# A change to a kernel

A Trainium2 kernel in raw Bass. Each change is traced through the code before it is run; then its result is given, and at the end why.

## The inputs

From the reference program:

~~~python
D_MODEL = 1024
BATCH = 1
SEQ = 256
DEPTH = 2
NORM_EPS = 1e-6
ROPE_THETA = 10000.0
Q_BLOCK = 128
A_HEADS = 8
A_HEAD_DIM = 64
IDX_HEADS = 8
IDX_DIM = 64
DSA_TOPK_MAX = 256
B_HEADS = 8
B_HEAD_DIM = 64
MOBA_BLOCK = 256
MOBA_TOPK = 3
MOBA_Q_CHUNK = 16
EVEN_COLS = (A_HEADS * A_HEAD_DIM,
             A_HEAD_DIM,
             A_HEAD_DIM,
             IDX_HEADS * IDX_DIM,
             IDX_DIM,
             IDX_HEADS,
             B_HEADS * B_HEAD_DIM,
             B_HEADS * B_HEAD_DIM,
             B_HEADS * B_HEAD_DIM)
EVEN_IN_COLS = int(sum(EVEN_COLS))
EVEN_SPLITS = tuple(int(c) for c in np.cumsum(EVEN_COLS)[:-1])
EVEN_OUT_COLS = A_HEADS * A_HEAD_DIM + B_HEADS * B_HEAD_DIM
C_HEADS = 16
C_NOPE = 64
C_ROPE = 32
C_V = 64
C_Q_RANK = 768
C_KV_RANK = 256
C_IN_COLS = C_Q_RANK + C_KV_RANK + C_ROPE
PEER_HEADS = 8
PEER_NKEYS = 128
PEER_N_EXPERTS = PEER_NKEYS * PEER_NKEYS
PEER_QDIM = 256
PEER_TOPK_HALF = 16
PEER_TOPK = 16
PEER_CHUNK = 128
def setup_inputs(seed=0):
    out = dict(first_inputs(seed))
    for name, value in second_inputs(seed + 1).items():
        if name != "x":
            out[name + "_2"] = value
    return out
def setup_inputs(seed=0):
    import zlib
    import numpy as np
    out = dict(_drawn_inputs(seed))
    spreads = {}
    factors = {'ffn_norm': 8.0,
     'mla_q_norm': 8.0,
     'mla_kv_norm': 7.363,
     'lambda_k1_2': 26.528,
     'lambda_q2_2': 2.801,
     'lambda_k2_2': 3.693,
     'diff_norm_g_2': 2.895}
    for name, (base, spread) in spreads.items():
        noise = np.random.default_rng([zlib.crc32(name.encode()), seed]).standard_normal(out[name].shape)
        drawn = base * np.exp(spread * noise) if base else spread * noise
        out[name] = __import__('jax').numpy.asarray(drawn.astype(out[name].dtype))
    for name, factor in factors.items():
        out[name] = (out[name] * factor).astype(out[name].dtype)
    return out
~~~

## The kernel

This version passes the check below. Parts that the changes do not touch are left out, as marked.

~~~python
from contextlib import ExitStack
import numpy as np
import concourse.bass as bass
from concourse import mybir
ALU = mybir.AluOpType
ACT = mybir.ActivationFunctionType
F32R = mybir.dt.float32r
F32 = mybir.dt.float32
I32 = mybir.dt.int32
U32 = mybir.dt.uint32
AX = mybir.AxisListType
P = 128
SEQ = 256
TILES = SEQ // P
D = 1024
DC = D // P
# ... lines 17 to 21 left out
RING = 8
DIAGS = 4
HD = 64
QA, KA, VA, IQ, IK, IW, QB, KB, VB = (int(c) for c in np.cumsum([0, 512, 64, 64, 512, 64, 8, 512, 512]))
EVEN_COLS = VB + 512
# ... lines 27 to 53 left out
def in_blocks(w, per, wide):
    rows, cols = w.shape
    chunks = w.reshape(rows // P, P, cols)
    return np.concatenate([chunks[k:k + per, :, n:n + wide].transpose(1, 0, 2).reshape(-1)
                           for n in range(0, cols, wide) for k in range(0, rows // P, per)])
class Banks:
    def __init__(self, views, full, free):
        self.views, self.full, self.free, self.n = views, full, free, 0
    def take(self):
        b, use = self.n % len(self.views), self.n // len(self.views)
        self.n += 1
        return Unit(self, b, use)
class Unit:
    def __init__(self, banks, b, use):
        self.ap, self.b, self.use = banks.views[b], b, use
        self.full, self.free = banks.full[b], banks.free[b]
    def wait_free(self, pe):
        if self.use:
            pe.wait_ge(self.free, self.use)
    def wait_full(self, eng):
        eng.wait_ge(self.full, self.use + 1)
    def wait_emptied(self, eng):
        eng.wait_ge(self.free, self.use + 1)
    def full_at(self):
        return self.full, self.use + 1
class Signal:
    def __init__(self, sem):
        self.sem, self.n = sem, 0
    def plan(self, k=1):
        self.n += k
        return self.n
class Chain:
    def __init__(self, eng, sem):
        self.eng, self.sem, self.n = eng, sem, 0
# ... lines 88 to 96 left out
def build(nc, a, out):
    with ExitStack() as ctx:
        def sb(name, shape, dt=F32):
            return ctx.enter_context(nc.sbuf_tensor("sb_" + name, shape, dt))
        def sem(name):
            return ctx.enter_context(nc.semaphore(name))
        psum = [ctx.enter_context(nc.psum_tensor(f"bank{i}", [P, 512], F32)) for i in range(2)]
        ps_scores = ctx.enter_context(nc.psum_tensor("ps_scores", [P, 4, SEQ], F32))
        ps_turn = [ctx.enter_context(nc.psum_tensor(f"ps_turn{i}", [P, 512], F32)) for i in range(2)]
        ps_acc = ctx.enter_context(nc.psum_tensor("ps_acc", [P, D], F32))
        x = sb("x", [P, TILES, D])
        h = sb("h", [P, TILES, D])
        mixed = sb("mixed", [P, TILES, 1056])
# ... lines 110 to 112 left out
        with ExitStack() as first_use:
            hT, work = (first_use.enter_context(nc.sbuf_tensor("sb_" + name, [P, n], F32))
                        for name, n in (("hT", DC * SEQ), ("work", 26880)))
        hT_r, work_r = (sb(name, [P, n], F32R) for name, n in (("hT_r", DC * SEQ), ("work_r", 26880)))
        hT = hT[:, :].rearrange("p (c s) -> p c s", c=DC)
# ... lines 118 to 124 left out
        ident = sb("ident", [P, P])
# ... lines 126 to 136 left out
        w_used = Signal(sem("w_used"))
        gain_landed = Signal(sem("gain_landed"))
        gain_used = Signal(sem("gain_used"))
        x_landed = [sem(f"x_landed{t}") for t in range(TILES)]
        consts_landed = sem("consts_landed")
        pool_made = sem("pool_made")
        pool_step = sem("pool_step")
        dve_step = sem("dve_step")
        act_step = sem("act_step")
        done = {e: sem(f"stage_done_{e}") for e in ("pe", "act", "dve")}
        var_ready = Signal(sem("var_ready"))
        root_ready = Signal(sem("root_ready"))
# ... lines 149 to 154 stand in the diff
        row_landed = [sem(f"row_landed{i}") for i in range(RING)]
        dot_ready = sem("dot_ready")
        diag_ready = sem("diag_ready")
        weight_ready = sem("weight_ready")
        slot_free = [sem(f"slot_free{i}") for i in range(RING)]
        hi_made = Signal(sem("hi_made"))
        lo_made = Signal(sem("lo_made"))
        turned_hi = Signal(sem("turned_hi"))
        squared = Signal(sem("squared"))
        out_landed = sem("out_landed")
# ... lines 165 to 167 left out
        turns = Banks([b[:, :] for b in ps_turn], *pair)
        pair = [sem(f"spare_full{i}") for i in range(2)], [sem(f"spare_free{i}") for i in range(2)]
        spare_banks = Banks([ps_acc[:, 0:512], ps_acc[:, 512:1024]], *pair)
        scores = Banks([ps_scores[:, :, :]], [sem("scores_full")], [sem("scores_free")])
        pair = [sem(f"two_scores_full{i}") for i in range(2)], [sem(f"two_scores_free{i}") for i in range(2)]
        two_scores = Banks([ps_scores[:, :, :], ps_acc[:, :].rearrange("p (n s) -> p n s", n=4)], *pair)
# ... lines 174 to 184 left out
        def point(us, filled="dve"):
# ... lines 186 to 197 left out
        def stage(pe=None, act=None, dve=None, points=(), us=1.0):
            stages.append({"pe": pe, "act": act, "dve": dve, "points": points, "after": point(us)})
# ... lines 200 to 221 left out
        kept_landed = [sem(f"kept_landed{i}") for i in range(RING)]
# ... lines 223 to 226 left out
        def kept_flat(r):
            _, chunks, cols = kept[r]
            return work[:, r * SLOT:r * SLOT + chunks * cols]
        def slot_ap(n):
            if isinstance(n, tuple):
                return kept_flat(n[1]).rearrange("p (c n) -> p c n", c=kept[n[1]][1])
            _, chunks, cols = stream[n]
# ... lines 234 to 239 left out
        def slot_flat(n):
            _, chunks, cols = stream[n]
# ... lines 242 to 246 left out
        def norm(src, dst, width, g, tiles=range(TILES)):
            act, dve, p, _ = norm_parts(src, dst, width, g, tiles)
            stage(act=act, dve=dve, points=[p], us=5.0)
        def norm_parts(src, dst, width, g, tiles):
            gains.append((g, width))
            number = len(gains)
# ... lines 253 to 278 left out
            def act(e):
                load_table(e, ACT.Sqrt)
                e.wait_ge(var_ready.sem, v_value)
                e.activation(root, var, ACT.Sqrt).then_inc(root_ready.sem, 1)
                p("act", e)
                if number < len(gains):
                    e.wait_ge(gain_used.sem, number)
                    load_gain(e, number)
            return act, dve, p, (gain_used.sem, number)
# ... lines 288 to 290 left out
        def turn(blocks):
            plan = [(srcs, dst, turns.take()) for srcs, dst in blocks]
            points = [point(1.0) for _ in plan]
            def pe(e):
                for (srcs, dst, u), p in zip(plan, points):
                    w = dst.shape[0]
                    u.wait_free(e)
                    for i, s in enumerate(srcs):
                        last = e.transpose(u.ap[0:w, i * P:(i + 1) * P], s, ident[:, :])
                    last.then_inc(u.full, 1)
                    p("pe", e)
            def empty(e, b):
                for (srcs, dst, u), p in zip(plan, points):
                    if u.b == b:
                        u.wait_full(e)
                        w, n = dst.shape[0], len(srcs)
                        src = u.ap[0:w, 0:n * P].rearrange("p (n t) -> p n t", n=n)
                        copy = e.copy if b == 0 else e.tensor_copy
                        copy(dst, src).then_inc(u.free, 1)
                    p(("act", "dve")[b], e)
            stage(pe=pe, act=lambda e: empty(e, 0), dve=lambda e: empty(e, 1), points=points)
        def turn_wide(src, dst, chunks, tiles=range(TILES)):
            blocks = []
            for t in tiles:
                for c0 in range(0, chunks, 4):
                    n = min(4, chunks - c0)
# ... lines 317 to 334 stand in the diff
                    bn = min(512, wn - b0)
                    units = [products.take() for _ in tiles]
                    plan.append((slots, b0, bn, n0 + b0, units, b0 == blocks[-1]))
                for s, k0 in slots:
# ... lines 339 to 346 stand in the diff
                        slot_wait(e, s)
                        sl = slot_ap(s)
                        for t, u in zip(tiles, units):
                            for k in range(per):
                                last = e.matmul(u.ap[:, 0:bn], xT[:, k0 + k, t * P:(t + 1) * P],
                                                sl[:, k, b0:b0 + bn], start=k0 + k == 0, stop=k0 + k == chunks - 1)
                            if k0 + per == chunks:
# ... lines 354 to 371 stand in the diff
        splits = []
        split_back = {}
        place_user = {}
        def plan_split(s, chunks, c0, c1, place, k0=0):
            m = len(splits)
            splits.append((s, chunks, c0, c1, place, place_user.get(place), k0))
            place_user[place] = m
            hi_made.plan()
            given_back[s] = (lo_made.sem, lo_made.plan())
            return m
        def halves_of(m):
            _, chunks, c0, c1, place, _, _ = splits[m]
            n = chunks * (c1 - c0)
            half = places[place].shape[1] // 2
            return [places[place][:, i * half:i * half + n].rearrange("p (c n) -> p c n", c=chunks) for i in range(2)]
        def split_act(e, m):
            s, chunks, c0, c1, _, before, k0 = splits[m]
# ... lines 389 to 391 left out
            e.copy(halves_of(m)[0], slot_ap(s)[:, k0:k0 + chunks, c0:c1]).then_inc(hi_made.sem, 1)
        def split_dve(e, m):
            s, chunks, c0, c1, _, _, k0 = splits[m]
            e.wait_ge(hi_made.sem, m + 1)
            high, low = halves_of(m)
            e.tensor_tensor(low, slot_ap(s)[:, k0:k0 + chunks, c0:c1], high, ALU.subtract).then_inc(lo_made.sem, 1)
# ... lines 398 to 405 left out
        def chunk_of(pair, k, t=None):
            cols = slice(0, SEQ) if t is None else slice(t * P, (t + 1) * P)
            return [q[k // 4][:, k % 4, cols] for q in pair]
        def turn_split_parts(src, pair, order, whole=None):
            plan = [(t, q, turns.take(), turned_hi.plan()) for t, q in order]
            def pe(e, i):
                t, q, u, _ = plan[i]
                u.wait_free(e)
                for c in range(4 * q, 4 * q + 4):
                    last = e.transpose(u.ap[:, (c - 4 * q) * P:(c - 4 * q + 1) * P], src(t)[:, c * P:(c + 1) * P], ident[:, :])
                last.then_inc(u.full, 1)
            def act(e, i):
                t, q, u, _ = plan[i]
                u.wait_full(e)
                if whole is not None:
                    e.copy(whole[:, 4 * q:4 * q + 4, :], u.ap.rearrange("p (n t) -> p n t", n=4))
                e.copy(pair[0][q][:, :, t * P:(t + 1) * P], u.ap.rearrange("p (n t) -> p n t", n=4)
                       ).then_inc(turned_hi.sem, 1)
            def dve(e, i):
                t, q, u, made = plan[i]
                e.wait_ge(turned_hi.sem, made)
                e.tensor_tensor(pair[1][q][:, :, t * P:(t + 1) * P], u.ap.rearrange("p (n t) -> p n t", n=4),
                                pair[0][q][:, :, t * P:(t + 1) * P], ALU.subtract).then_inc(u.free, 1)
            return pe, act, dve, [u for _, _, u, _ in plan]
        def project_split(pair, w, chunks, cols, empty, engine, ring, ahead, ready):
            block = blocks_of(w, chunks, cols, 4, 512)
            plan, order, waiting, n_splits = [], [], None, 0
            for b, c0 in enumerate(range(0, cols, 512)):
                n = min(512, cols - c0)
                ms = []
                for k0 in range(0, chunks, 4):
# ... lines 437 to 440 left out
                    if waiting is not None:
                        order.append(("empty", waiting))
                        waiting = None
                units = [(products, spare_banks)[b % 2].take() for _ in range(TILES)]
# ... lines 445 to 449 left out
            order.append(("empty", waiting))
            def pe(e):
                for c0, n, ms, units in plan:
                    for u in units:
                        u.wait_free(e)
                    for i, m in enumerate(ms):
# ... lines 456 to 459 left out
                        for t, u in enumerate(units):
# ... lines 461 to 463 left out
                            if m == ms[-1]:
                                last.then_inc(u.full, 1)
                        if m != ms[-1]:
                            last.then_inc(w_used.sem, 1)
            def other(name):
                def run(e):
                    for what, i in order[ahead:]:
                        if what == "split":
                            (split_act if name == "act" else split_dve)(e, i)
                        elif name == engine:
                            c0, n, _, units = plan[i]
                            for t, u in enumerate(units):
                                u.wait_full(e)
# ... lines 477 to 483 stand in the diff
            n = heads * half
            flat_probs = probs[:, :, :, :].rearrange("p a b c -> p (a b c)")
            tmp = [flat_probs[:, i * n:(i + 1) * n].rearrange("p (a b) -> p a b", a=heads) for i in range(4)]
            def dve(e):
                link = chains["dve"]
                link.add(e.tensor_tensor(tmp[0], x1, c, ALU.mult))
                link.add(e.tensor_tensor(tmp[1], x2, s, ALU.mult))
# ... lines 491 to 497 stand in the diff
            def dve(e):
                for s, p in zip(steps, points):
                    s(e)
                    p("dve", e)
            stage(dve=dve, points=points)
        def attend(groups, maps_in=scores, beside=lambda n: None):
            plan = []
            apart = []
            one_bank = len(maps_in.views) == 1
# ... lines 507 to 531 left out
            def pe(e):
                def score(g):
# ... lines 534 to 536 left out
                    last.then_inc(g["s"].full, 1)
                def turn_probs(n, g):
                    e.wait_ge(probs_ready.sem, g["p"])
                    for c, u in enumerate(g["turns"]):
# ... lines 541 to 545 left out
                        last.then_inc(u.full, 1)
                def sum_values(n, g):
# ... lines 548 to 551 left out
                    for i in range(g["n_turned"]):
                        o = 0 if g["kind"] == "joint" else i
                        for c in range(g["chunks"]):
                            first = c == 0 and (i == 0 or g["kind"] != "joint")
# ... lines 556 to 558 left out
                    last.then_inc(u.full, 1)
# ... lines 560 to 573 left out
            def empty_turns(e, n, g):
                for c, u in enumerate(g["turns"]):
                    u.wait_full(e)
                    k = g["n_turned"]
                    e.copy(probsT[:, n % 2, c, 0:k, :], u.ap[:, 0:k * P].rearrange("p (n t) -> p n t", n=k)
                           ).then_inc(u.free, 1)
            def act(e):
# ... lines 581 to 583 left out
                for n, g in enumerate(plan):
# ... lines 585 to 588 left out
                    if g["kind"] == "stick":
# ... lines 590 to 593 left out
                        e.activation(az, az, ACT.Ln, bias=1.0).then_inc(from_act.sem, 1)
# ... lines 595 to 619 left out
            def dve(e):
                link = chains["dve"]
                def soften(n, g):
# ... lines 623 to 653 left out
                    e.wait_ge(g["s"].free, g["s"].use + 1)
# ... lines 655 to 660 left out
                def combine(n, g):
# ... lines 662 to 664 left out
                    e.wait_ge(from_act.sem, g["a2"])
# ... lines 666 to 674 left out
                def take_out(n, g):
# ... lines 676 to 681 left out
                    src = g["out"].ap[:, 0:k * HD].rearrange("p (n d) -> p n d", n=k)
# ... lines 683 to 692 left out
                    last.then_inc(g["out"].free, 1)
# ... lines 694 to 719 left out
        ang_v, sin_v = to_act.plan(), from_act.plan()
# ... lines 721 to 734 left out
        def angles_act(e):
            e.wait_ge(to_act.sem, ang_v)
            e.activation(sin[:, :, :], ang, ACT.Sin)
            e.activation(cos[:, :, :], turns_n, ACT.Sin).then_inc(from_act.sem, 1)
# ... lines 739 to 746 left out
        stage(pe=wait_pool_pe, act=load_root_table, dve=wait_x_dve)
        X = lambda t: x[:, t, :]
        H = lambda t: h[:, t, :]
# ... lines 750 to 752 left out
        def copy_to(buf):
            return lambda e, ps, t, c0, n: e.copy(buf[:, t, c0:c0 + n], ps)
        mixedT = per_query.rearrange("p (c s) -> p c s", s=SEQ)
        R_QA, R_KA, R_IQ, R_IK, R_QB, R_KB = 0, 512, 640, 1152, 1280, 1792
        proj = work[:, 16384:16384 + KB]
        index_qT = work[:, 18120:18632].rearrange("p (c s) -> p c s", s=P)
        keep_bias = work[:, 18632:18888]
        rank = work[:, 18888:19144]
        attn_qT = work[:, 19144:20168].rearrange("p (c s) -> p c s", s=P)
        key_T = work[:, 20480:22016].rearrange("p (c s) -> p c s", s=SEQ)
        values = work[:, 22016:23168].rearrange("p (t n) -> p t n", t=TILES)
        proj_kb = work[:, 23168:23680]
# ... lines 765 to 770 stand in the diff
                                (VB, EVEN_COLS, values[:, t, HD:])):
                f0, f1 = max(c0, s0), min(c0 + n, s1)
                if f0 < f1:
                    last = e.copy(dst[:, f0 - s0:f1 - s0], ps[:, f0 - c0:f1 - c0])
            return last
        def query(qT, i):
# ... lines 777 to 810 stand in the diff
                        s = iws[:, 4 * j + i:4 * j + i + 1]
                        if j == 0 and i == 0:
                            link(e.tensor_scalar(rk, src, s, None, ALU.mult))
                        elif i < 3:
                            link(e.scalar_tensor_tensor(rk, src, s, rk, ALU.mult, ALU.add))
                        else:
# ... lines 817 to 839 stand in the diff
            def pe(e):
                e.wait_ge(*made)
                for q, u in enumerate(units):
                    u.wait_free(e)
                    for i in range(4):
                        c = 4 * q + i
                        last = e.transpose(u.ap[:, i * P:(i + 1) * P], h[:, 1, c * P:(c + 1) * P], ident[:, :])
                    last.then_inc(u.full, 1)
                for u in units:
                    u.wait_emptied(e)
                project_pe(e)
            def act(e):
                for q, u in enumerate(units):
                    u.wait_full(e)
# ... lines 854 to 892 stand in the diff
                groups.append(dict(
                    kind="softmax", tile=t, scale=HD ** -0.5, bias=keep_bias[:, 0:P * (t + 1)],
                    maps=[(query(attn_qT, i), key(KEY_A, i, t)) for i in hs],
                    values=[lambda c: values[:, c, 0:HD]] * 4,
                    out_ap=mixed[:, t, 256 * j:256 * j + 256].rearrange("p (n d) -> p n d", d=HD)))
            for j in range(2):
                hs = range(4 * j, 4 * j + 4)
                groups.append(dict(
                    kind="softmax", tile=t, scale=HD ** -0.5, bias=of(causal, t),
                    maps=[(query(attn_qT, 8 + i), key(i // 2, i, t)) for i in hs],
                    values=[(lambda c, i=i: values[:, c, HD + i * HD:HD + (i + 1) * HD]) for i in hs],
# ... lines 904 to 923 left out
        keys_landed = Signal(sem("keys_landed"))
# ... lines 925 to 930 left out
        def route(layer, t, beside=None, halved=False):
# ... lines 932 to 944 left out
            other = beside() if beside else None
            e_in, e_out = to_act.plan(), from_act.plan()
            routed[layer, t] = [experts_ready.plan() for _ in lots]
            made = [point(7.0, "pe") for _ in range(4)] + [point(7.0, "pe")]
            ranked = [point(us) for us in [6.0] + 5 * [3.5] + [6.0] + 6 * [4.5]]
            def pe(e):
                def score(b):
# ... lines 952 to 958 left out
                    last.then_inc(u.full, 1)
                for b, (slots, u) in enumerate(plan):
# ... lines 961 to 969 left out
                    last.then_inc(u.full, 1)
# ... lines 971 to 978 left out
            def act(e):
                if other:
                    other["first_act"](e)
                def take_scores(b):
                    u = key_units[b]
                    u.wait_full(e)
                    e.copy(key_scores[:, 4 * b:4 * b + 4, :], u.ap.rearrange("p (n t) -> p n t", n=4)
                           ).then_inc(u.free, 1)
                for b, (_, u) in enumerate(plan):
                    u.wait_full(e)
                    e.copy(qT[:, 4 * b:4 * b + 4, :], u.ap.rearrange("p (n t) -> p n t", n=4)).then_inc(u.free, 1)
# ... lines 990 to 998 left out
                e.activation(share[:, t, :], share[:, t, :], ACT.Exp).then_inc(from_act.sem, 1)
            def dve(e):
# ... lines 1001 to 1029 left out
                def select(lot, ready):
# ... lines 1031 to 1048 left out
                    row, col = hi[:, picks], lo[:, picks]
# ... lines 1050 to 1099 left out
        def start_experts(layer, t):
            n0 = len(gathers) * P
# ... lines 1102 to 1118 left out
            def act(e, i):
                k = i - 1
                if 0 <= k < P:
# ... lines 1122 to 1127 left out
                    else:
                        link(scaled)
                        number = f["number"][k]
# ... lines 1131 to 1134 left out
            def pe(e, i):
                k = i - LAG
                if k >= 0 and f["adder"][k] == "pe":
                    n = n0 + k
                    number = f["number"][k]
                    e.wait_ge(row_landed[n % RING], 16 * (n // RING + 1))
                    e.wait_ge(diag_ready, number + 1)
                    for b in range(2):
                        last = e.matmul(ps_acc[:, b * 512:(b + 1) * 512], diag[:, number % DIAGS, :],
                                        ring[:, n % RING, D + b * 512:D + (b + 1) * 512],
                                        start=k == f["first_pe"], stop=k == f["last_pe"])
                    last.then_inc(slot_free[n % RING], 1)
# ... lines 1147 to 1185 left out
            def dve(e):
                link = chains["dve"]
                part("dve")(e)
                e.wait_ge(*freed(f["n0"] + f["last_pe"]))
                if f["last_dve"] is not None:
                    e.wait_ge(*freed(f["last_dve"]))
                for b in range(2):
                    link.add(e.tensor_tensor(x[:, t, b * 512:(b + 1) * 512], x[:, t, b * 512:(b + 1) * 512],
                                             ps_acc[:, b * 512:(b + 1) * 512], ALU.add))
                link.wait()
            stage(pe=part("pe"), act=part("act"), dve=dve)
        def feed_forward(layer, tiles, beside=None, halved=False):
# ... lines 1198 to 1300 left out
            def act(e):
                e.wait_ge(to_act.sem, l_in)
                e.activation(stat[:, 8:10], stat[:, 8:10], ACT.Exp).then_inc(from_act.sem, 1)
                p("act", e)
# ... lines 1305 to 1317 left out
        VALUES = ((S_V, 0), (D_V, 256), (F_V, 1024), (E_V, 1280))
# ... lines 1319 to 1362 left out
            def act(e):
                for b, slots, parts, p in plan:
                    for u, turned_cols, row_cols in parts:
                        u.wait_full(e)
                        at = 0
                        for _, n, width, to in turned_cols:
                            last = e.copy(to, u.ap[0:width, at:at + n * P].rearrange("p (n t) -> p n t", n=n))
                            at += n * P
                        for _, n, to in row_cols:
                            last = e.copy(to, u.ap[:, 0:n])
                        last.then_inc(u.free, 1)
                    p("act", e)
# ... lines 1375 to 1388 left out
            def act(e):
                link = chains["act"]
                e.wait_ge(to_act.sem, f_in)
                link(e.activation(f1, f1, ACT.Exp))
                e.activation(f1, f1, ACT.Ln, bias=1.0).then_inc(from_act.sem, 1)
# ... lines 1394 to 1429 left out
            def dve(e):
                for part, p in zip((first_dve, then_dve, last_dve), points):
                    part(e)
                    p("dve", e)
# ... lines 1434 to 1504 left out
            def act(e):
                for i, (b, n, slots, u, turned_before, unit, ms) in enumerate(plan):
                    split_ahead(e, split_act, i, 0)
                    u.wait_full(e)
                    e.copy(rows[:, 512 * b:512 * b + n], u.ap[:, 0:n]).then_inc(u.free, 1)
                    split_ahead(e, split_act, i, 1)
                    if i == 1:
                        forget_act(e)
# ... lines 1513 to 1554 left out
            def pe(e):
                u.wait_free(e)
                for s, k0 in slots:
                    slot_wait(e, s)
                    for k in range(4):
                        last = e.matmul(u.ap, hT[:, k0 + k, 0:P], slot_ap(s)[:, k, :], start=k0 + k == 0,
                                        stop=k0 + k == DC - 1)
                    if k0 == 0:
                        last.then_inc(w_used.sem, 1)
                last.then_inc(u.full, 1)
            def act(e):
                u.wait_full(e)
                e.copy(first_gates[:, b * 512:(b + 1) * 512], u.ap).then_inc(u.free, 1)
# ... lines 1568 to 1572 left out
            def pe(e):
                apart[0]["pe"](e)
                e.wait_ge(*parts[1][3])
                turn_pe(e, 0)
                turn_pe(e, 1)
                for g in apart[1:]:
                    g["pe"](e)
            def act(e):
                for norm_act, _, _, _ in parts:
                    norm_act(e)
                apart[0]["act"](e)
                turn_act(e, 0)
                turn_act(e, 1)
                for g in apart[1:]:
                    g["act"](e)
            def dve(e):
                for i, (_, norm_dve, _, made) in enumerate(parts):
                    norm_dve(e)
                    e.wait_ge(*made)
                turn_dve(e, 0)
                turn_dve(e, 1)
            stage(pe=pe, act=act, dve=dve)
        def attend_second(t, banks, tmp, bias, cum, beside=lambda n: None):
            w = P * (t + 1)
            def query(first, i):
                return queries_T[(i % 2) * HD:(i % 2) * HD + HD, first + i // 2, :]
# ... lines 1599 to 1656 left out
            def act(e):
                load_table(e, ACT.Sqrt)
                e.wait_ge(var_ready.sem, v_value)
                e.activation(root, var, ACT.Sqrt).then_inc(root_ready.sem, 1)
                p("act", e)
# ... lines 1662 to 1677 left out
        diff_act, diff_dve, diff_point, _ = diff_norm_parts(0)
        stage(act=diff_act, dve=diff_dve, points=[diff_point])
# ... lines 1680 to 1693 left out
            def pe(e):
                u = second_gates["unit"]
                u.wait_free(e)
                for s, k0 in zip(slots, (0, 4)):
                    slot_wait(e, s)
                    for k in range(k0, k0 + 4):
                        last = e.matmul(u.ap, whole[:, k, :], slot_ap(s)[:, k - k0, :], start=k == 0, stop=k == DC - 1)
                    last.then_inc(u.full if k0 else w_used.sem, 1)
# ... lines 1702 to 1711 left out
        diff_act, diff_dve, _, heads_made = diff_norm_parts(1)
        turn_pe, turn_act, turn_dve, turn_units = turn_split_parts(H, m_pair, [(0, 0), (0, 1), (1, 0), (1, 1)])
        plan = []
# ... lines 1715 to 1736 left out
        for k0 in (0, 4):
# ... lines 1738 to 1741 left out
        for k0, b, m in out_plan:
# ... lines 1743 to 1878 left out
        stage(pe=gate_pe, act=gate_act, dve=gate_dve)
        first_row = Signal(sem("first_row"))
        def norm_both(dst, g, pair=None):
# ... lines 1882 to 1890 left out
            def pe(e):
                for i in range(4):
                    e.wait_ge(row_sem[i], row_made[i])
                    turned_pe(e, i)
            def act(e):
                e.activation(squares[1], X(1), ACT.Square, scale=D ** -0.5, accum_out=stat[:, 1:2]).then_inc(from_act.sem, 1)
                e.wait_ge(var_ready.sem, v_value)
                e.activation(root, var, ACT.Sqrt).then_inc(root_ready.sem, 1)
                if pair:
                    for i in range(4):
                        turned_act(e, i)
                if number < len(gains):
                    e.wait_ge(gain_used.sem, number)
                    load_gain(e, number)
# ... lines 1905 to 2000 left out
        stage(pe=up_pe, act=up_act, dve=up_dve)
# ... lines 2002 to 2084 left out
    blocks = {n: in_blocks(got[n][0], *blocking(got[n].shape[1] // P)) for n in (
        "hyb_w_in", "hyb_w_out", "mla_w_in", "mla_w_uq", "mla_w_ukv", "mla_w_out", "w_out_2", "w_up_2", "w_down_2")}
# ... lines 2087 to 2111 left out
~~~

## The check

Each version is built for the chip and then run in the instruction-level simulator with its race detector on. The run must end, and the outputs must be finite and agree with the reference within bounds. A version can fail by a data race, a semaphore race, a deadlock, NaN or inf, wrong values, a read of memory that it has not written, or a refusal by the build. The simulator fills memory that was never written with NaN and refuses most reads of bytes that still belong to an earlier tile. The race detector takes semaphore waits and drains, with what follows from them, as order. Queue order serves between TensorE's matmuls and transposes, except in the row-tile case below; on another engine it does not order a compute instruction's write after an earlier compute instruction's read, whatever the distance. It also counts as data races, when nothing orders them, two engines on one PSUM bank and 32-partition quadrant, reads included; two matmuls from different row tiles of one tiling mode into one bank and quadrant; and two Pool instructions in which different Q7 cores both read or both write the same 16 partitions, the cores being counted from each operand's start partition. A wait on an engine's compute instruction covers its earlier compute instructions. Most reads of SBUF or PSUM bytes last written under another tensor's name are refused, padding included.

## Change 1, to the kernel above

~~~diff
--- before.py
+++ after.py
@@ -149,6 +149,7 @@
         maxes_ready = Signal(sem("maxes_ready"))
         probs_ready = Signal(sem("probs_ready"))
         relu_used = Signal(sem("relu_used"))
+        rotated = Signal(sem("rotated"))
         to_act = Signal(sem("to_act"))
         from_act = Signal(sem("from_act"))
         experts_ready = Signal(sem("experts_ready"))
@@ -317,18 +318,19 @@
                     blocks.append(([src(t)[:, c * P:(c + 1) * P] for c in range(c0, c0 + n)],
                                    dst[:, c0:c0 + n, t * P:(t + 1) * P]))
             turn(blocks)
-        def project(xT, w, chunks, cols, empty, engine, tiles=range(TILES), first=None):
-            pe, other, points, _ = project_parts(xT, w, chunks, cols, empty, engine, tiles, first)
+        def project(xT, w, chunks, cols, empty, engine, tiles=range(TILES)):
+            pe, other, points, _ = project_parts(xT, w, chunks, cols, empty, engine, tiles)
             stage(pe=pe, points=points, **{engine: other})
-        def project_parts(xT, w, chunks, cols, empty, engine, tiles, first=None, keeps=0):
+        def project_parts(xT, w, chunks, cols, empty, engine, tiles, keeps=0, order=None):
             per, wide = blocking(chunks)
             plan = []
             block = blocks_of(w, chunks, cols, per, wide)
-            for n0 in range(0, cols, wide):
+            for i, b in enumerate(order or range(-(-cols // wide))):
+                n0 = b * wide
                 wn = min(wide, cols - n0)
                 slots = []
                 for k in range(0, chunks, per):
-                    r = n0 // wide * (chunks // per) + k // per
+                    r = i * (chunks // per) + k // per
                     slots.append((keep(r, block(k, n0), per, wn) if r < keeps else weights(block(k, n0), per, wn), k))
                 blocks = range(0, wn, 512)
                 for b0 in blocks:
@@ -339,8 +341,8 @@
                     last_use = units[-1].full_at() if k0 + per == chunks else (w_used.sem, w_used.plan())
                     given_back[s] = last_use
             points = [point(len(tiles) * chunks * bn * 0.0017, "pe") for _, _, bn, _, _, _ in plan]
-            def pe(e):
-                for (slots, b0, bn, _, units, ends_slot), p in zip(plan, points):
+            def pe(e, between=None):
+                for i, ((slots, b0, bn, _, units, ends_slot), p) in enumerate(zip(plan, points)):
                     for u in units:
                         u.wait_free(e)
                     for s, k0 in slots:
@@ -354,18 +356,21 @@
                                 last.then_inc(u.full, 1)
                         if ends_slot and k0 + per < chunks:
                             last.then_inc(w_used.sem, 1)
+                        if between:
+                            between(e, i, k0 // per)
                     p("pe", e)
-            def other(e):
-                if first:
-                    first[engine](e)
-                for (_, _, bn, c0, units, _), p in zip(plan, points):
+            def other(e, between=None):
+                for i, ((_, _, bn, c0, units, _), p) in enumerate(zip(plan, points)):
                     for t, u in zip(tiles, units):
                         u.wait_full(e)
                         empty(e, u.ap[:, 0:bn], t, c0, bn).then_inc(u.free, 1)
+                    if between:
+                        between(e, i)
                     p(engine, e)
-            def emptied(e, col):
-                units = next(units for _, _, bn, c0, units, _ in plan if c0 + bn >= col)
-                units[-1].wait_emptied(e)
+            def emptied(e, first, last):
+                for _, _, bn, c0, units, _ in plan:
+                    if c0 < last and first < c0 + bn:
+                        units[-1].wait_emptied(e)
             return pe, other, points, emptied
         places = [work_r[:, 2 * SLOT * i:2 * SLOT * (i + 1)] for i in range(4)] + [
             work_r[:, 0:SLOT], work_r[:, 3 * SLOT:4 * SLOT], work_r[:, 3072:3072 + SLOT], work_r[:, 12804:12804 + SLOT]]
@@ -477,7 +482,7 @@
                                 empty(e, u.ap[:, 0:n], t, c0, n).then_inc(u.free, 1)
                 return run
             return pe, other("act"), other("dve"), [i for _, i in order[:ahead]]
-        def rotate(src, dst, heads, half, t, stride=1):
+        def rotate(src, dst, heads, half, t, stride=1, made=None):
             c = cos[:, t, 0:32:stride].unsqueeze(1).to_broadcast([P, heads, half])
             s = sin[:, t, 0:32:stride].unsqueeze(1).to_broadcast([P, heads, half])
             x1, x2 = src[:, :, 0, :], src[:, :, 1, :]
@@ -491,7 +496,12 @@
                 link.add(e.tensor_tensor(tmp[2], x1, s, ALU.mult))
                 link(e.tensor_tensor(tmp[3], x2, c, ALU.mult))
                 link.add(e.tensor_tensor(dst[:, :, 0, :], tmp[0], tmp[1], ALU.subtract))
-                link(e.tensor_tensor(dst[:, :, 1, :], tmp[2], tmp[3], ALU.add))
+                last = e.tensor_tensor(dst[:, :, 1, :], tmp[2], tmp[3], ALU.add)
+                if made:
+                    last.then_inc(rotated.sem, 1)
+                    e.wait_ge(rotated.sem, made)
+                else:
+                    link(last)
             return dve
         def dve_stage(steps):
             points = [point(3.0) for _ in steps]
@@ -765,6 +775,7 @@
         rot = work[:, 23680:25984]
         relu = work[:, 23680:24704].rearrange("p (a b) -> p a b", a=4)
         KEY_A, KEY_I = 4, 5
+        EVEN_ORDER = (1, 2, 0, 3, 4, 5)
         iws = stat[:, 56:64]
         def empty_even(e, ps, t, c0, n):
             for s0, s1, dst in ((VA, VA + HD, values[:, t, 0:HD]), (0, KB, proj), (KB, VB, proj_kb),
@@ -777,34 +788,30 @@
             return qT[(i % 2) * HD:(i % 2) * HD + HD, i // 2, :]
         def key(c, i, t):
             return key_T[(i % 2) * HD:(i % 2) * HD + HD, c, 0:(t + 1) * P]
-        def index(t):
+        def index_parts(t, units, relus, points=()):
             w = P * (t + 1)
             w_scale = 8 ** -0.5 * 64 ** -0.5
-            units = [scores.take() for _ in range(2)]
             used_values = [relu_used.plan() for _ in range(2)]
             rk = rank[:, 0:w]
-            points = [point(5.0) for _ in range(6)]
             def pe(e):
                 for j, u in enumerate(units):
                     u.wait_free(e)
+                    ap = u.ap if len(u.ap.shape) == 3 else u.ap.rearrange("p (a b) -> p a b", a=4)
                     for i in range(4):
-                        last = e.matmul(u.ap[:, (i % 2) * 2 + i // 2, 0:w], query(index_qT, 4 * j + i),
+                        last = e.matmul(ap[:, (i % 2) * 2 + i // 2, 0:w], query(index_qT, 4 * j + i),
                                         key(KEY_I, i, t), start=True, stop=True)
                     last.then_inc(u.full, 1)
-                for p in points:
-                    p("pe", e)
             def act(e):
-                for u, used in zip(units, used_values):
+                for u, used, relu in zip(units, used_values, relus):
+                    ap = u.ap if len(u.ap.shape) == 3 else u.ap.rearrange("p (a b) -> p a b", a=4)
                     u.wait_full(e)
-                    if used > 1:
+                    if used > 1 and relu is relus[0]:
                         e.wait_ge(relu_used.sem, used - 1)
-                    e.activation(relu[:, :, 0:w], u.ap[:, :, 0:w], ACT.Relu).then_inc(u.free, 1)
-                for p in points:
-                    p("act", e)
+                    e.activation(relu[:, :, 0:w], ap[:, :, 0:w], ACT.Relu).then_inc(u.free, 1)
             def dve(e):
                 link = chains["dve"]
                 link(e.tensor_scalar(iws, proj[:, IW:IW + 8], w_scale, None, ALU.mult))
-                for j, (u, used) in enumerate(zip(units, used_values)):
+                for j, (u, used, relu) in enumerate(zip(units, used_values, relus)):
                     u.wait_emptied(e)
                     for i in range(4):
                         src = relu[:, (i % 2) * 2 + i // 2, 0:w]
@@ -817,23 +824,103 @@
                             e.scalar_tensor_tensor(rk, src, s, rk, ALU.mult, ALU.add).then_inc(relu_used.sem, 1)
                             e.wait_ge(relu_used.sem, used)
                 link(e.tensor_tensor(rk, rk, of(causal, t), ALU.add))
-                points[0]("dve", e)
-                points[1]("dve", e)
+                for p in points[0:2]:
+                    p("dve", e)
                 m8 = stat[:, 48:56]
                 for n in range(DSA_KEEP // 8):
                     link(e.max(m8, rk))
                     link(e.match_replace(rk, m8, rk, TAKEN))
-                    if n % 2:
+                    if n % 2 and points:
                         points[2 + n // 2]("dve", e)
                 kb = keep_bias[:, 0:w]
                 link(e.tensor_scalar(kb, rk, TAKEN / 2, NEG, ALU.is_gt, ALU.mult))
                 link(e.tensor_tensor(kb, kb, of(causal, t), ALU.add))
-            stage(pe=pe, act=act, dve=dve, points=points)
+            return pe, act, dve
+        def index(t):
+            points = [point(5.0) for _ in range(6)]
+            score_pe, relu_act, rank_dve = index_parts(t, [scores.take() for _ in range(2)], [relu, relu], points)
+            def pe(e):
+                score_pe(e)
+                for p in points:
+                    p("pe", e)
+            def act(e):
+                relu_act(e)
+                for p in points:
+                    p("act", e)
+            stage(pe=pe, act=act, dve=rank_dve, points=points)
+        def first_projection(angles):
+            columns = (QA, KA), (KA, VA), (KA, VA), (IQ, IK), (IK, IW), (IK, IW), (QB, KB), (KB, VB)
+            R_QUERIES, R_KEYS, R_IQS, R_IKS, R_QBS, R_KBS = (rotated.n + n for n in (6, 2, 3, 5, 7, 8))
+            made = (6, 1, 2, 3, 4, 5, 7, 8)
+            base = rotated.n
+            steps = rotations(0, [base + n for n in made])
+            for _ in made:
+                rotated.plan()
+            project_pe, project_act, _, emptied = project_parts(hT, a["hyb_w_in"], DC, EVEN_COLS, empty_even, "act",
+                                                                [0], RING, EVEN_ORDER)
+            blocks = [(part, turns.take()) for part in turned_heads(0)]
+            relus = [mixed[:, 1, i * 512:(i + 1) * 512].rearrange("p (a b) -> p a b", a=4) for i in range(2)]
+            score_pe, relu_act, rank_dve = index_parts(0, [spare_banks.take() for _ in range(2)], relus)
+            def turned_pe(e, i, number):
+                (srcs, _), u = blocks[i]
+                e.wait_ge(rotated.sem, number)
+                u.wait_free(e)
+                for j, s in enumerate(srcs):
+                    last = e.transpose(u.ap[:, j * P:(j + 1) * P], s, ident[:, :])
+                last.then_inc(u.full, 1)
+            def turned_copy(e, i):
+                (srcs, dst), u = blocks[i]
+                u.wait_full(e)
+                copy = e.copy if u.b == 0 else e.tensor_copy
+                copy(dst, u.ap[:, 0:len(srcs) * P].rearrange("p (n t) -> p n t", n=len(srcs))).then_inc(u.free, 1)
+            def between_pe(e, i, half):
+                at = 2 * i + half
+                if at == 4:
+                    turned_pe(e, 0, R_IQS)
+                elif at == 5:
+                    turned_pe(e, 1, R_IKS)
+                elif at == 6:
+                    for _, u in blocks[0:2]:
+                        u.wait_emptied(e)
+                    score_pe(e)
+                elif at == 7:
+                    turned_pe(e, 2, R_QUERIES)
+                elif at == 10:
+                    turned_pe(e, 3, R_QBS)
+            def pe(e):
+                project_pe(e, between_pe)
+                turned_pe(e, 4, R_KBS)
+            def between_act(e, i):
+                if i == 1:
+                    turned_copy(e, 0)
+                elif i == 2:
+                    relu_act(e)
+                elif i == 3:
+                    turned_copy(e, 2)
+            def act(e):
+                angles["act"](e)
+                project_act(e, between_act)
+                turned_copy(e, 4)
+            def dve(e):
+                angles["dve"](e)
+                e.wait_ge(from_act.sem, sin_v)
+                for i in (1, 2, 3, 4, 5):
+                    emptied(e, *columns[i])
+                    steps[i](e)
+                turned_copy(e, 1)
+                emptied(e, *columns[0])
+                steps[0](e)
+                rank_dve(e)
+                for i in (6, 7):
+                    emptied(e, *columns[i])
+                    steps[i](e)
+                turned_copy(e, 3)
+            stage(pe=pe, act=act, dve=dve)
         def enter_hybrid():
             norm_act, norm_dve, _, made = norm_parts(X, H, D, a["attn_norm"][0:1, :], [1])
             units = [turns.take() for _ in range(2)]
             project_pe, project_act, _, _ = project_parts(hT, a["hyb_w_in"], DC, EVEN_COLS, empty_even, "act", [1],
-                                                            keeps=RING)
+                                                            RING, EVEN_ORDER)
             def dve(e):
                 e.wait_ge(x_landed[1], 16)
                 norm_dve(e)
@@ -854,39 +941,35 @@
                     e.copy(hT[:, 4 * q:4 * q + 4, P:2 * P], u.ap.rearrange("p (n t) -> p n t", n=4)).then_inc(u.free, 1)
                 project_act(e)
             return {"first_act": norm_act, "first_dve": dve, "pe": pe, "act": act}
-        def hybrid(t, score_banks, first=None):
+        def rotations(t, numbers):
+            steps = []
+            for (part, src, dst, heads), made in zip(
+                    ((proj, QA, R_QA, 8), (proj, KA, R_KA, 1), (proj, KA, R_KA + HD, 1), (proj, IQ, R_IQ, 8),
+                     (proj, IK, R_IK, 1), (proj, IK, R_IK + HD, 1), (proj, QB, R_QB, 8), (proj_kb, 0, R_KB, 8)), numbers):
+                sv, dv = (b[:, o:o + heads * HD].rearrange("p (a b c) -> p a b c", a=heads, b=2)
+                          for b, o in ((part, src), (rot, dst)))
+                steps.append(rotate(sv, dv, heads, HD // 2, t, made=made))
+            return steps
+        def turned_heads(t):
+            def rot_chunks(first, n):
+                return [rot[:, first + c * P:first + (c + 1) * P] for c in range(n)]
+            now = slice(t * P, (t + 1) * P)
+            return [(rot_chunks(R_IQ, 4), index_qT),
+                    (rot_chunks(R_KA, 1) + rot_chunks(R_IK, 1), key_T[:, KEY_A:KEY_I + 1, now]),
+                    (rot_chunks(R_QA, 4), attn_qT[:, 0:4, :]),
+                    (rot_chunks(R_QB, 4), attn_qT[:, 4:8, :]),
+                    (rot_chunks(R_KB, 4), key_T[:, 0:4, now])]
+        def hybrid(t, score_banks, angles=None):
             tiles = [t]
             if t == 0:
                 norm(X, H, D, a["attn_norm"][0:1, :], tiles)
                 turn_wide(H, hT, DC, tiles)
-            steps = []
-            for part, src, dst, heads in ((proj, QA, R_QA, 8), (proj, KA, R_KA, 1), (proj, KA, R_KA + HD, 1),
-                                          (proj, IQ, R_IQ, 8), (proj, IK, R_IK, 1), (proj, IK, R_IK + HD, 1),
-                                          (proj, QB, R_QB, 8), (proj_kb, 0, R_KB, 8)):
-                sv, dv = (b[:, o:o + heads * HD].rearrange("p (a b c) -> p a b c", a=heads, b=2)
-                          for b, o in ((part, src), (rot, dst)))
-                steps.append(rotate(sv, dv, heads, HD // 2, t))
             if t:
-                dve_stage(steps)
+                dve_stage(rotations(t, [None] * 8))
+                turn(turned_heads(t))
+                index(t)
             else:
-                project_pe, project_act, _, emptied = project_parts(hT, a["hyb_w_in"], DC, EVEN_COLS, empty_even, "act",
-                                                                    tiles, first, RING)
-                def rotate_behind(e):
-                    first["dve"](e)
-                    e.wait_ge(from_act.sem, sin_v)
-                    for col, rotate_heads in zip((VA, VA, VA, IK, IW, IW, KB, VB), steps):
-                        emptied(e, col)
-                        rotate_heads(e)
-                stage(pe=project_pe, act=project_act, dve=rotate_behind)
-            def rot_chunks(first, n):
-                return [rot[:, first + c * P:first + (c + 1) * P] for c in range(n)]
-            now = slice(t * P, (t + 1) * P)
-            turn([(rot_chunks(R_IQ, 4), index_qT),
-                  (rot_chunks(R_KA, 1) + rot_chunks(R_IK, 1), key_T[:, KEY_A:KEY_I + 1, now]),
-                  (rot_chunks(R_QA, 4), attn_qT[:, 0:4, :]),
-                  (rot_chunks(R_QB, 4), attn_qT[:, 4:8, :]),
-                  (rot_chunks(R_KB, 4), key_T[:, 0:4, now])])
-            index(t)
+                first_projection(angles)
             groups = []
             for j in range(2):
                 hs = range(4 * j, 4 * j + 4)
~~~

### Trace

1. Hunks in order.
   - New `rotated` semaphore.
   - `project` and `project_parts` lose `first` and gain `order` and `between`. The slot number comes from position `i`, and `emptied` takes a column range.
   - `rotate` gains `made`.
   - `EVEN_ORDER` is added.
   - `index` is split into `index_parts(t, units, relus, points)`, with 3-D or 2-D PSUM views.
   - New `first_projection` threads rotations, turns and the index scores of tile 0 through the projection. It uses `turns`, `spare_banks` (halves of `ps_acc`) and `mixed[:, 1, :]`.
   - `enter_hybrid` passes `EVEN_ORDER`.
   - `rotations` and `turned_heads` are factored out, and `hybrid` calls them.

2. Projection order. The offsets are QA 0, KA 512, VA 576, IQ 640, IK 1152, IW 1216, QB 1224, KB 1736, VB 2248, end 2760. Order (1, 2, 0, 3, 4, 5) gives columns 512–1023, 1024–1535, 0–511, 1536–2047, 2048–2559, 2560–2759. The slot is `i * 2 + k // per`, so r 0 to 7 hold blocks 1, 2, 0, 3, all 512 wide. `enter_hybrid` uses the same order, so tile 1 asks for the same blocks in the same kept slots. The 200-column block stays last. How `keep` matches them is left out; the printed indices agree.

3. Does `emptied` cover every column a rotation reads? IQ..IK is 640–1152: positions 0 and 1 are both waited. QB..KB is 1224–1736: positions 1 and 3. KB..VB is 1736–2248: positions 3 and 4. QA..KA is position 2. The head weights at 1216–1223 are in position 1, waited on before `steps[4]`. Covered.

4. `rotated` values. `made = (6, 1, 2, 3, 4, 5, 7, 8)` and DVE runs steps 1, 2, 3, 4, 5, 0, 6, 7, so increments arrive as 1 to 8. The first half of `dst` is written by the subtract, which carries only the chain increment. The following add carries `rotated`, and a wait on an engine's compute instruction covers its earlier compute instructions. PE waits at 3, 5, 6, 7, 8 therefore cover both halves of each source. With `made` None, `link(last)` remains for tile 1.

5. Can PE, ACT and DVE block each other?
   - at=4: PE waits for 3. DVE needs positions 0 and 1 emptied, which ACT does before waiting in `turned_copy(e, 0)`; PE then fills that bank.
   - at=5: PE waits for 5. Position 2 is already full, and DVE goes on to steps 4 and 5.
   - at=6: `wait_emptied` needs ACT's copy 0 and DVE's copy 1, both reachable. Then scores are issued; ACT, past position 2, sits in `relu_act`.
   - at=7: PE waits for 6. DVE needs position 2, emptied before `relu_act`.
   - at=10: PE waits for 7, after `rank_dve`, whose inputs came from at=6. Position 4 is full by then, for `steps[7]`.
   - End: PE waits for 8, then ACT copies block 4.
   No cycle appears.

6. Do turned copies reach the right engine? Two chunks of `turn_wide` precede, and the five takes alternate banks. If earlier takes are even, the banks are 0, 1, 0, 1, 0: ACT copies 0, 2, 4 and DVE copies 1, 3. That matches the calls. Earlier takes are not all printed, but both copy routines pick the method from `u.b`, and the visible ones come in pairs.

7. `relu` buffers. The old `relu` overlaps `rot` at work 23680, and R_QA is still unread at at=6. The new buffers are `mixed[:, 1, 0:512]` and `512:1024`, inside 1056 columns. For t=0 the uses are 1 and 2; the second has a buffer of its own, so `relu is relus[0]` rightly skips the wait. For t=1 both entries are the same object, and waits 2 and 3 remain. Each buffer is written by ACT before DVE's `wait_emptied` read. Closed.

8. Index scores in PSUM. Old units came from `scores`, the view `ps_scores` `[P, 4, SEQ]`. One map is 256 fp32 = 1 KiB, so indices 0 and 1 are in one 2 KiB bank and 2 and 3 in the next. The index `(i % 2) * 2 + i // 2` sends i=0, 2 to the first bank and i=1, 3 to the second. The operands are `qT[(i % 2) * HD:(i % 2) * HD + HD, ...]` and the like slice of `key_T`: i=0, 2 start at partition 0, i=1, 3 at partition 64. These are K=64 matmuls on row tiles 0 and 64, one bank for each row tile.

9. New units come from `spare_banks`: `ps_acc[:, 0:512]`, exactly 512 fp32 = 2 KiB, one bank. `u.ap.rearrange("p (a b) -> p a b", a=4)` gives four maps of 128 columns at bytes 0, 512, 1024, 1536.
   - i=0: row tile 0, bytes 0–511.
   - i=1: row tile 64, bytes 1024–1535.
   - i=2: row tile 0, bytes 512–1023.
   - i=3: row tile 64, bytes 1536–2047.
   All four have 128 output partitions, so every quadrant of the same bank is written from both row tiles.

10. Does anything separate i=0 from i=1? The loop issues four matmuls back to back; `last.then_inc(u.full, 1)` follows only the fourth, with no wait between. Queue order between TensorE instructions does not serve across row tiles of one tiling mode that write one bank and quadrant. The Trainium skill's PSUM page says that two TensorE writes from different row tiles of one tiling mode into one bank and quadrant raise the collision error, at four or more fp32 columns; here there are 128. The same happens for j=1 in `ps_acc[:, 512:1024]`. No branch avoids it.

11. Remaining use of `ps_acc`: later `two_scores` writes follow PE's wait for `rotated` 7, which lies after `rank_dve` and its waits on both units. That reuse is ordered. The open products group at half 0 is in another bank and keeps its bits.

12. Weighing: waits, counts, slot order and buffers close. The row-tile conflict at at=6 of tile 0 is met on every schedule, well before any output. The forecast is a data race by PSUM bank conflict.

Verdict before the run: it fails with a data race (chance of passing: 4 in 100).

### Result

The version failed with a data race.

~~~text
PsumBankConflict: PSUM bank conflict (core 0): PE WRITE(ps_acc) and the earlier PE WRITE(ps_acc) both use PSUM bank 6, partitions 0-31, and nothing orders them: the earlier instruction is PE instruction #43 and engine PE is only synchronized with PE instructions through #38. PSUM collision: two Tensor Engine matmuls from different row tiles (stationary operands at SBUF partitions 0 and 64, tiling mode 64x128) write the same PSUM bank quadrant (partitions 0-127 and 0-127) without ordering. The PE array runs different row tiles of one tiling mode concurrently; on trn2 this is NRT error 1004 (PSUM_COLLISION) at 4 or more fp32 columns per matmul and silently wrong sums at 1-2 columns.
Prior Instruction I-11331 :  PE Matmult wait:S[turn_free1]>=2 out=[dt.float32@ps_acc_set:[[1024, 128], [1, 128]]] in=[dt.float32@sb_work_set+21760:[[26880, 64], [1, 128]], dt.float32@sb_work_set+18120:[[26880, 64], [1, 128]]] start_tensor_calc=True stop_tensor_calc=True tile_size=(64, 128) tile_position=(0, 0) 
Current Instruction I-11332 :  PE Matmult out=[dt.float32@ps_acc_set+256:[[1024, 128], [1, 128]]] in=[dt.float32@sb_work_set+1742080:[[26880, 64], [1, 128]], dt.float32@sb_work_set+1738440:[[26880, 64], [1, 128]]] start_tensor_calc=True stop_tensor_calc=True tile_size=(64, 128) tile_position=(64, 0) 
~~~

## Trying a fix

Steps 8 to 10 found it: instructions I-11331 and I-11332 are maps i=0 and i=1 of j=0, at row tiles 0 and 64, both in PSUM bank 6, which is `ps_acc[:, 0:512]`. A repair must give each row tile its own bank, as `scores` already does.

~~~diff
--- before.py
+++ after.py
@@ -861,5 +861,5 @@
             blocks = [(part, turns.take()) for part in turned_heads(0)]
             relus = [mixed[:, 1, i * 512:(i + 1) * 512].rearrange("p (a b) -> p a b", a=4) for i in range(2)]
-            score_pe, relu_act, rank_dve = index_parts(0, [spare_banks.take() for _ in range(2)], relus)
+            score_pe, relu_act, rank_dve = index_parts(0, [scores.take() for _ in range(2)], relus)
             def turned_pe(e, i, number):
                 (srcs, _), u = blocks[i]
~~~

In `ps_scores` each map takes 1 KiB, so i=0 and i=2 share one bank and i=1 and i=3 the next. The new risk is that j=1 now waits for the first Relu, but ACT reaches `relu_act` after position 2, without needing j=1. The counts of `scores` and `spare_banks` return to those of the passing version. A second fault in left-out lines, such as an overlap with `mixed[:, 1, :]`, could still appear; otherwise a pass is expected. Chance of passing: 83 in 100.

The patched version passed the check.

The run confirms that the rest of change 1 holds once the units come from `scores`; the patched version was not run on a chip. The patch cures the fault, but gives up the overlap of the j=1 matmuls with the first Relu. "A repair must give each row tile its own bank" is too strong: an ordering wait between the row tiles would also serve. The unused 2-D branch in `index_parts` would still pack both row tiles into a one-bank unit.

## Why change 1 failed

The rule comes from the message and from the Trainium skill's PSUM page: matmuls from different row tiles of one tiling mode may not write one PSUM bank and quadrant unordered. Before the change the index took its units from `scores`, whose maps lie 256 columns apart, so that each bank belonged to one row tile.

A chip would be harmed: the skill page gives error 1004 at four or more fp32 columns, and each matmul here has 128 (not run).

The trace in hindsight. Steps 8 to 10 decided it, and they hold. Step 1 is loose on one point that did not matter: `project` only loses `first`, `project_parts` gains `order`, and `between` is an argument of the functions `pe` and `other` inside it.

Step 6 rested partly on left-out lines for the parity of `turns`. The printed `turn_free1>=2` fits two earlier takes, since `wait_emptied` on block 1 then waits for use 1 plus 1. The patched version changes one line and leaves the rotation counts, the slot order and the `mixed` buffers alone, so its pass supports steps 2 to 5 and 7. Step 11 concerned the `spare_banks` units, which the patched version replaces; PE's wait for `rotated` 7 after `rank_dve` likewise orders later writes to `ps_scores`.

To carry over. When matmuls whose operands start at different partitions are moved to a smaller PSUM view, recompute the byte range of each output and check that no bank and quadrant receives two row tiles of one tiling mode without an ordering wait or drain.
